# A change to a kernel

A Trainium2 kernel in Tile. Each change is traced through the code before it is run; then its result is given, and at the end why.

## The inputs

From the reference program:

~~~python
D_MODEL = 1024
BATCH = 1
SEQ = 512
DEPTH = 2
CHUNK = 64
Q_BLOCK = 128
PLE_DIM = 256
RMS_EPS = 1e-6
SB_HEADS = 8
SB_HEAD_DIM = 64
SB_WIDTH = SB_HEADS * SB_HEAD_DIM
DA_HEADS = 4
DA_HEAD_DIM = 64
DA_V_DIM = 2 * DA_HEAD_DIM
DA_QK_WIDTH = DA_HEADS * 2 * DA_HEAD_DIM
DA_WIDTH = DA_HEADS * DA_V_DIM
ROPE_THETA = 500000.0
ROPE_DIM = DA_HEAD_DIM // 4
N_GROUPS = 4
EXPERTS_PER_GROUP = 8
N_EXPERTS = N_GROUPS * EXPERTS_PER_GROUP
TOP_K = 2
EXPERT_HIDDEN = 256
MOE_BLOCK = 256
IN_SIZES = (SB_WIDTH, SB_WIDTH, SB_WIDTH, DA_QK_WIDTH, DA_QK_WIDTH, DA_WIDTH, D_MODEL, D_MODEL)
IN_WIDTH = sum(IN_SIZES)
IN_OFFSETS = tuple(int(o) for o in np.cumsum(IN_SIZES)[:-1])
DEPTH_2 = 1
EPS = 1e-6
D_FF = 2816
MLA_HEADS = 8
MLA_Q_RANK = 384
MLA_KV_RANK = 256
MLA_NOPE = 64
MLA_ROPE = 32
MLA_V = 64
MLA_THETA = 10000.0
MLA_WIDTH = MLA_HEADS * MLA_V
DIL_HEADS = 8
DIL_HEAD_DIM = 64
DIL_PATTERNS = ((128, 1), (512, 4), (2048, 16))
DIL_WIDTH = DIL_HEADS * DIL_HEAD_DIM
def setup_inputs(seed=0):
    out = dict(first_inputs(seed))
    for name, value in second_inputs(seed + 1).items():
        if name != "x":
            out[name + "_2"] = value
    return out
def setup_inputs(seed=0):
    import zlib
    import numpy as np
    out = dict(_drawn_inputs(seed))
    spreads = {}
    factors = {'b_router_group': 3.806, 'g_ple': 4.359, 'q_norm_g_2': 6.069, 'ffn2_post_g_2': 3.583}
    for name, (base, spread) in spreads.items():
        noise = np.random.default_rng([zlib.crc32(name.encode()), seed]).standard_normal(out[name].shape)
        drawn = base * np.exp(spread * noise) if base else spread * noise
        out[name] = __import__('jax').numpy.asarray(drawn.astype(out[name].dtype))
    for name, factor in factors.items():
        out[name] = (out[name] * factor).astype(out[name].dtype)
    return out
~~~

## The kernel

This version passes the check below. Parts that the changes do not touch are left out, as marked.

~~~python
import math
from contextlib import ExitStack
from itertools import chain
import ml_dtypes
import numpy as np
import concourse.bass as bass
from concourse import mybir
F = mybir.dt.float32
R = mybir.dt.float32r
BF = mybir.dt.bfloat16
I32 = mybir.dt.int32
U32 = mybir.dt.uint32
AF = mybir.ActivationFunctionType
ALU = mybir.AluOpType
AX = mybir.AxisListType
S = 512
NT = 4
D = 1024
KT = 8
DEPTH = 2
EPS = 1e-6
NE = 32
CAP = 64
ROUNDS = S // CAP
NRAW, NMORE = 3, 2
NSPLIT, MSPLIT = 2, 3
NEGBIG = -1e30
BF16 = ml_dtypes.bfloat16
def _inv(theta, half):
    return (1.0 / (np.float32(theta) ** (np.arange(half, dtype=np.float32) / np.float32(half)))).astype(np.float32)
INV1 = (np.float32(500000.0) ** (-np.arange(0, 16, 2, dtype=np.float32) / np.float32(16))).astype(np.float32)
INV2 = _inv(500000.0, 8)
INVM = _inv(10000.0, 16)
def _cols(v):
    return np.ascontiguousarray(v.reshape(-1, 128).T)
def _stat(w, kt):
    m = w.shape[1] // 128
    return w.reshape(kt, 128, m, 128).transpose(2, 1, 0, 3).reshape(m, 128, kt * 128)
def _mov(w, kt):
    n = w.shape[1]
    return w.reshape(kt, 128, n).transpose(1, 0, 2).reshape(128, kt * n)
def _pair(a, b):
    return np.concatenate([a, b], axis=-1)
# ... lines 44 to 56 left out
    tiles = lambda a: a.reshape(NT, 128, S).transpose(1, 0, 2)
# ... lines 58 to 60 left out
def layouts(i):
# ... lines 62 to 67 left out
    vec, at = [], {}
    def col(name, v):
        c = _cols(v)
        at[name] = (sum(x.shape[1] for x in vec), c.shape[1])
        vec.append(c)
# ... lines 73 to 86 left out
    two = lambda t: t.reshape(-1, 2, 128, t.shape[2]).transpose(0, 2, 1, 3).reshape(-1, 128, 2 * t.shape[2])
# ... lines 88 to 108 left out
        ex.append(np.concatenate([gu, dn], axis=2).reshape(NE, 128, 3, 2048).transpose(0, 2, 1, 3))
# ... lines 110 to 134 left out
    return o, at
def weave(*parts):
    live = [[g, n, 0] for g, n in parts]
    while live:
        w = min(live, key=lambda w: (w[2] + 0.5) / w[1])
        w[2] += 1
        if next(w[0], live) is live:
            live.remove(w)
class Pool:
    def __init__(self, pool, bufs):
        self.pool, self.bufs = pool, bufs
    def tile(self, shape, dt, tag, name, bufs=1):
        return self.pool.tile(shape, dt, tag=tag, name=name, bufs=self.bufs.get(tag, bufs))
class Ahead:
    def __init__(self, b, gain=None, back=None, keep=None):
        self.b, self.gain, self.back, self.keep = b, gain, back, keep
        self.xs, self.xg, self.t = [], [], 0
    def tile(self, x, square=True, quick=False):
        b, nc, t = self.b, self.b.nc, self.t
        if self.gain is not None:
            g = b.g(self.gain)[:, t:t + 1]
            hi, lo = b.pair()
            if self.keep is None:
                if quick:
                    nc.vector.tensor_scalar(hi, x, g, None, op0=ALU.mult)
                else:
                    nc.scalar.activation(hi, x, AF.Copy, scale=g)
                nc.vector.scalar_tensor_tensor(lo, x, g, hi.bitcast(F), op0=ALU.mult, op1=ALU.subtract)
            else:
                f = self.keep.tile([128, S], F, tag="xg", name=b.name("xg"), bufs=KT)
                nc.vector.tensor_scalar(f, x, g, None, op0=ALU.mult)
                b.parts(f, hi, lo)
                self.xg.append(f)
            self.xs.append((hi, lo))
        if self.back is not None:
            nc.sync.dma_start(self.back[:, t], x)
        self.t += 1
        if square:
            self.square(t, x)
    def square(self, t, x):
        b, nc = self.b, self.b.nc
        if t == 0:
            self.sum = b.kp.tile([128, S], F, tag="ssq", name=b.name("ssq"), bufs=1)
            nc.scalar.activation(self.sum, x, AF.Square)
        else:
            sq = b.kp.tile([128, S], F, tag="ta", name=b.name("sq"), bufs=2)
            nc.scalar.activation(sq, x, AF.Square)
            if t == KT - 1:
                self.sums = [self.sum, sq]
            else:
                nc.vector.tensor_add(self.sum, self.sum, sq)
    def rstd(self):
        return self.b.rstd(self.sums, D)
class Store:
    def __init__(self, b, out):
        self.b, self.out, self.t = b, out, 0
    def square(self, t, x):
        pass
    def tile(self, x, square=True, quick=False):
        self.b.nc.sync.dma_start(self.out[:, self.t], x)
        self.t += 1
class Build:
    def __init__(self, tc, I, at, taps=None):
        self.tc, self.nc, self.I, self.at, self.taps = tc, tc.nc, I, at, taps
        self.ctx = ExitStack()
        self.uid = 0
        self.cp = self.ctx.enter_context(tc.tile_pool(name="const", bufs=1))
        self.pp = self.ctx.enter_context(tc.tile_pool(name="psum", bufs=1, space=bass.MemoryType.PSUM))
        self.used = [0] * 8
        self.banks(acc=2, s=3, t=3)
        self.dp = self.ctx.enter_context(tc.tile_pool(name="dram", bufs=1, space=bass.MemoryType.DRAM))
        self.xp = self.ctx.enter_context(tc.tile_pool(name="acts", bufs=1))
        self.wp = self.ctx.enter_context(tc.tile_pool(name="weights", bufs=1))
        self.kp = self.ctx.enter_context(tc.tile_pool(name="work", bufs=1))
        self.more, self.turn, self.sturn = None, 0, 0
# ... lines 210 to 212 left out
    def name(self, s):
        self.uid += 1
        return f"{s}_{self.uid}"
    def table(self, which):
        ins = self.nc.scalar.preload_act_table_set(which)
        for i in self.set_users:
            self.order(ins, i)
        if self.set_load is not None and not self.set_users:
            self.order(ins, self.set_load)
        self.set_users, self.set_load = [], ins
    def order(self, later, earlier):
        self.tc.add_manual_dep(later.ins, earlier.ins.name,
                               mybir.DependencyInfo(mybir.DependencyClass.NoSync, mybir.DependencyReason.DATA),
                               reason="table sets")
    def act(self, out, in_, func, **kw):
        ins = self.nc.scalar.activation(out, in_, func, **kw)
        self.order(ins, self.set_load)
        self.set_users.append(ins)
        return ins
    def tap(self, name, ap):
        if self.taps and name in self.taps:
            self.nc.sync.dma_start(self.taps[name], ap)
    def pool(self, ctx, name, side="left", **bufs):
        return Pool(ctx.enter_context(self.tc.tile_pool(name=self.name(name), bufs=1, side=side, reuse_waits="tile")), bufs)
    def xtile(self, name="x"):
        return self.xp.tile([128, S], F, tag="x", name=self.name(name), bufs=KT)
    def pair(self, name="xs"):
        return (self.xp.tile([128, S], R, tag="xh", name=self.name(name + "h"), bufs=KT),
                self.xp.tile([128, S], R, tag="xl", name=self.name(name + "l"), bufs=KT))
    def banks(self, **n):
        banks = iter(range(8))
        self.rings = {tag: [next(banks) for _ in range(k)] for tag, k in n.items()}
        self.rings["wide"] = self.rings["acc"] + self.rings["s"]
    def acc(self):
        return self.ps("wide" if self.wide else "acc")
    def ps(self, tag):
        bank = min(self.rings[tag], key=lambda i: self.used[i])
        self.used[bank] = max(self.used) + 1
        return self.pp.tile([128, 512], F, tag=f"bank{bank}", name=self.name(tag), bufs=1)
    def load(self, ap, ring=None):
# ... lines 253 to 257 left out
        if ring == "more" or (ring is None and self.more is not None and self.turn >= NRAW):
            t = self.more.tile([128, 2048], F, tag="more", name=self.name("more"), bufs=NMORE)
        else:
            t = self.wp.tile([128, 2048], F, tag="raw", name=self.name("raw"), bufs=NRAW)
# ... lines 262 to 264 left out
    def split(self, raw, c0, n, lo_eng=None):
        pool, bufs = self.wp, NSPLIT
        if self.more is not None:
            self.sturn = (self.sturn + 1) % (NSPLIT + MSPLIT)
            if self.sturn >= NSPLIT:
                pool, bufs = self.more, MSPLIT
        hi = pool.tile([128, 1024], R, tag="whi", name=self.name("whi"), bufs=bufs)
        lo = pool.tile([128, 1024], R, tag="wlo", name=self.name("wlo"), bufs=bufs)
        src = raw[:, c0:c0 + n]
        self.nc.scalar.copy(hi[:, :n], src)
        (lo_eng or self.nc.vector).tensor_sub(lo[:, :n], src, hi[:, :n].bitcast(F))
        return hi, lo
    def parts(self, src, hi, lo, hi_eng=None, lo_eng=None):
        if (hi_eng or self.nc.scalar) is self.nc.scalar:
            self.nc.scalar.copy(hi, src)
        else:
            hi_eng.tensor_copy(hi, src)
        (lo_eng or self.nc.vector).tensor_sub(lo, src, hi.bitcast(F))
    def mm3(self, out, wh, wl, xh, xl, first, last):
        mm = self.nc.tensor.matmul
        mm(out, wh, xh, start=first, stop=False)
        mm(out, wh, xl, start=False, stop=False)
        mm(out, wl, xh, start=False, stop=last)
    def constants(self):
        nc, cp = self.nc, self.cp
        T = lambda shape, dt, name: cp.tile(shape, dt, name=name)
        def ld(name, dt=F, once=False):
            ap = self.I[name]
            t = T(list(ap.shape), dt, "in_" + name) if not once else self.kp.tile([128, 512], F, tag="ta", name=name, bufs=2)
            t = t[:, :ap.shape[1]]
            (nc.scalar if name == "vec" else nc.sync).dma_start(t, ap)
            return t
# ... lines 297 to 300 left out
        self.identb, self.notbefore, self.later = kb[:, 0:128], kb[:, 128:256], kb[:, 256:384]
# ... lines 302 to 305 left out
        self.negtri, self.before = T([128, 128], R, "negtri"), T([128, 128], R, "before")
        self.negones, self.onesr = T([128, 128], R, "negones"), T([128, 128], R, "onesr")
# ... lines 308 to 312 left out
    def lambdas(self):
        nc = self.nc
        lam = self.kp.tile([128, 512], F, tag="ta", name="lam", bufs=2)
        nc.sync.dma_start(lam, self.I["lam"])
        for l in range(DEPTH):
# ... lines 318 to 320 left out
            sm = self.cp.tile([128, 2], F, name=f"lamsm{l}")
            nc.vector.tensor_reduce(sm, pr, axis=AX.X, op=ALU.add)
            self.act(sm, sm, AF.Exp)
            lm = self.cp.tile([128, 2], F, name=f"lam{l}")
# ... lines 325 to 328 left out
    def angles(self, name, pos, inv, sign, rows, tile):
        nc = self.nc
        ang, ps = tile(F), tile(I32)
# ... lines 332 to 340 left out
        d = self.dp.tile([128, 2, S], F, name=self.name("angles"))
# ... lines 342 to 344 left out
    def table_of(self, name, pool):
        t = pool.tile([128, 2, S], F, tag="tab" + name, name=self.name("tab"))
        self.nc.sync.dma_start(t, self.tabs[name])
        return t[:, 0], t[:, 1]
# ... lines 349 to 368 left out
    def g(self, name):
        a, n = self.at[name]
        return self.vec[:, a:a + n]
    def newton(self, m, shape):
        nc, pool = self.nc, self.kp
        i = pool.tile(shape, I32, tag="nwi", name=self.name("nwi"), bufs=2)
        y = pool.tile(shape, F, tag="nwy", name=self.name("nwy"), bufs=4)
        a = pool.tile(shape, F, tag="nwa", name=self.name("nwa"), bufs=2)
        nc.vector.tensor_scalar(i, m.bitcast(I32), 1, None, op0=ALU.arith_shift_right)
        V = nc.vector
        V.tensor_scalar(y.bitcast(I32), i, -1.0, float(0x5f374908), op0=ALU.mult, op1=ALU.add)
        V.scalar_tensor_tensor(a, y, -0.501 * 0.375, y, op0=ALU.mult, op1=ALU.mult)
        V.tensor_mul(a, a, m)
        V.scalar_tensor_tensor(y, a, 1.50187414 * 0.375, y, op0=ALU.add, op1=ALU.mult)
        V.scalar_tensor_tensor(a, y, 64 / 9, y, op0=ALU.mult, op1=ALU.mult)
        V.tensor_mul(a, a, m)
        V.scalar_tensor_tensor(a, a, -10 / 3, a, op0=ALU.add, op1=ALU.mult)
        V.scalar_tensor_tensor(y, a, 5.0, y, op0=ALU.add, op1=ALU.mult)
        return y
    def rstd(self, sums, n):
        nc, pool = self.nc, self.kp
        pm = self.ps("t")
        for i, ssum in enumerate(sums):
            for t in range(NT):
                nc.tensor.matmul(pm[:, t:t + 1], ssum[:, t * 128:(t + 1) * 128], self.ones[:, 0:1], start=(i == 0 and t == 0),
                                 stop=(i == len(sums) - 1), skip_group_check=True)
        m = pool.tile([128, NT], F, tag="rm", name=self.name("rm"), bufs=2)
        nc.vector.tensor_scalar(m, pm[:, 0:NT], 1.0 / n, EPS, op0=ALU.mult, op1=ALU.add)
        return self.newton(m, [128, NT])
    def spread(self, rcol, pool=None, tag="rb", scale=1.0):
        nc = self.nc
        pb = self.ps("t")
        for t in range(NT):
            nc.tensor.matmul(pb[:, t * 128:(t + 1) * 128], rcol[:, t:t + 1].to_broadcast([128, 128]), self.ident, start=True, stop=True)
        out = (pool or self.kp).tile([128, 512], F, tag=tag, name=self.name(tag), bufs=1 if pool else 2)
        nc.scalar.activation(out, pb, AF.Copy, scale=scale)
        return out
    def dense(self, acc, raw, c0, kt, xs, k0=0, first=True, last=True):
        done = 0
        while done < kt:
            n = min(kt - done, 8)
            wh, wl = self.pieces.pop((id(raw), c0), None) or self.split(raw, c0 + done * 128, n * 128)
            for j in range(n):
                k = done + j
                xh, xl = xs[k0 + k]
                s = slice(j * 128, (j + 1) * 128)
                self.mm3(acc, wh[:, s], wl[:, s], xh, xl, first and k == 0, last and k == kt - 1)
            done += n
    def both_dense(self, accs, raw, xs):
        ws = [self.pieces.pop((id(raw), i * 1024), None) or self.split(raw, i * 1024, 1024) for i in range(2)]
        for k in range(KT):
            for acc, (wh, wl) in zip(accs, ws):
                s = slice(k * 128, (k + 1) * 128)
                self.mm3(acc, wh[:, s], wl[:, s], *xs[k], k == 0, k == KT - 1)
    def to_tokens(self, acc, pool):
        nc = self.nc
        raw = pool.tile([128, 512], F, tag="tsp", name=self.name("raw2"), bufs=2)
        nc.scalar.copy(raw, acc)
        pt = self.ps("t")
        for t in range(NT):
            s = slice(t * 128, (t + 1) * 128)
            nc.tensor.transpose(pt[:, s], raw[:, s], self.ident)
        return pt
    def values(self, pt, rcol, hi, lo):
        nc = self.nc
        for t in range(NT):
            src = pt[:, t * 128:(t + 1) * 128]
            h, l = hi(t), lo(t)
            if len(h.shape) == 3:
                src = src.rearrange("p (a b) -> p a b", a=h.shape[1])
            nc.scalar.activation(h, src, AF.Copy, scale=rcol[:, t:t + 1])
            nc.vector.scalar_tensor_tensor(l, src, rcol[:, t:t + 1], h.bitcast(F), op0=ALU.mult, op1=ALU.subtract)
    def roped(self, acc, scale, rb, tab, pool, tag):
        nc = self.nc
        T = lambda t: pool.tile([128, 512], F, tag=t, name=self.name(t), bufs=3)
        f, c = T("tsp"), T("ta")
        nc.vector.scalar_tensor_tensor(f, acc, scale, rb, op0=ALU.mult, op1=ALU.mult)
        pb = self.ps("t")
        nc.tensor.matmul(pb, self.swap, f, start=True, stop=True)
        nc.gpsimd.tensor_mul(c, f, tab[0])
        nc.vector.tensor_mul(f, pb, tab[1])
        nc.vector.tensor_add(f, f, c)
        return self.both(f, pool, tag)
    def both(self, f, pool, tag):
        hi = pool.tile([128, 512], R, tag=tag + "h", name=self.name(tag + "h"), bufs=4)
        lo = pool.tile([128, 512], R, tag=tag + "l", name=self.name(tag + "l"), bufs=4)
        self.parts(f, hi, lo, lo_eng=self.nc.gpsimd)
        return hi, lo
    def stick(self, b, q, k, vs, h, pool, y, o):
        nc = self.nc
        (qh, ql), (kh, kl) = q, k
        p = slice(b, b + 64)
        sps = {}
        ws = {}
        for kt in reversed(range(NT)):
            c0 = kt * 128
            n = S - c0
            kk, qq = slice(c0, c0 + 128), slice(c0, S)
            z = self.ps("s")[:, :n]
            self.mm3(z, kh[p, kk], kl[p, kk], qh[p, qq], ql[p, qq], True, True)
            nc.tensor.matmul(z[:, 0:128], self.identb, self.notbefore, start=False, stop=True, skip_group_check=True)
            ta = pool.tile([128, 512], F, tag="ta", name=self.name("ta"), bufs=2)[:, :n]
            nc.scalar.activation(ta, z, AF.Abs)
            self.act(ta, ta, AF.Exp, scale=-1.0)
            self.act(ta, ta, AF.Ln, bias=1.0)
            sp = pool.tile([128, 512], F, tag="tsp", name=self.name("tsp"), bufs=2)[:, :n]
            nc.vector.scalar_tensor_tensor(sp, z, 0.0, ta, op0=ALU.max, op1=ALU.add)
            sh = pool.tile([128, n], R, tag=f"sph{kt}", name=self.name("sph"), bufs=1)
            sl = pool.tile([128, n], R, tag=f"spl{kt}", name=self.name("spl"), bufs=1)
            self.parts(sp, sh, sl, hi_eng=nc.vector)
            sps[kt] = (sh, sl)
            mm = nc.tensor.matmul
            for x in (sh, sl):
                mm(z, self.negtri, x, start=False, stop=(kt == NT - 1 and x is sl), skip_group_check=True)
            for k2 in range(kt + 1, NT):
                for x in sps[k2]:
                    mm(z[:, (k2 - kt) * 128:], self.negones, x, start=False, stop=(k2 == NT - 1 and x is sps[k2][1]),
                       skip_group_check=True)
            w = pool.tile([128, 512], F, tag="tw", name=self.name("tw"), bufs=2)[:, :n]
            self.act(w, z, AF.Exp)
            if not o:
                o.append(self.ps("o"))
            mm(o[0][p, c0:], vs[kt][:, h * 64:(h + 1) * 64], w, start=(kt == NT - 1), stop=(kt == 0), skip_group_check=True)
            if kt == 0:
                o.append(b)
                if len(o) == 3:
                    nc.scalar.copy(y, o[0])
            yield
    def differential(self, q, k, vs, lam, gs, pool, y):
        nc = self.nc
        mm = nc.tensor.matmul
        (qh, ql), (kh, kl) = q, k
        at = [pool.tile([128, 512], F, tag="u", name=self.name("at"), bufs=12) for _ in range(NT)]
        for qt in range(NT):
            n = 128 * (qt + 1)
            qq = slice(qt * 128, n)
            es = []
            st = pool.tile([128, 4], F, tag="dst", name=self.name("dst"), bufs=3)
            for m in range(2):
                p = slice(m * 64, m * 64 + 64)
                s = self.ps("s")[:, :n]
                self.mm3(s, qh[p, qq], ql[p, qq], kh[p, :n], kl[p, :n], True, True)
                mm(s[:, n - 128:], self.identb, self.later, start=False, stop=True, skip_group_check=True)
                nc.vector.tensor_reduce(st[:, m:m + 1], s, axis=AX.X, op=ALU.max, negate=True)
                e = pool.tile([128, 512], F, tag="ta", name=self.name("ta"), bufs=2)[:, :n]
                self.act(e, s, AF.Exp, bias=st[:, m:m + 1], accum_out=st[:, 2 + m:3 + m])
                es.append(e)
            rs = pool.tile([128, 2], F, tag="drs", name=self.name("drs"), bufs=2)
            nc.vector.reciprocal(rs, st[:, 2:4])
            nc.vector.tensor_mul(rs[:, 1:2], rs[:, 1:2], lam)
            nc.vector.tensor_scalar(es[1], es[1], rs[:, 1:2], None, op0=ALU.mult)
            a = pool.tile([128, 512], F, tag="tsp", name=self.name("tsp"), bufs=2)[:, :n]
            nc.vector.scalar_tensor_tensor(a, es[0], rs[:, 0:1], es[1], op0=ALU.mult, op1=ALU.add)
            pt = self.ps("t")
            for kt in range(qt + 1):
                nc.tensor.transpose(pt[:, kt * 128:(kt + 1) * 128], a[:, kt * 128:(kt + 1) * 128], self.ident)
            for kt in range(qt + 1):
                nc.scalar.copy(at[kt][:, qq], pt[:, kt * 128:(kt + 1) * 128])
            yield
        o = self.ps("t")
        for kt in range(NT):
            c = slice(kt * 128, S)
            mm(o[:, c], vs[kt], at[kt][:, c], start=(kt == 0), stop=(kt == NT - 1), skip_group_check=True)
        of = pool.tile([128, 512], F, tag="tw", name=self.name("tw"), bufs=2)
        nc.scalar.copy(of, o)
        sq = pool.tile([128, 512], F, tag="ta", name=self.name("ta"), bufs=2)
        nc.scalar.activation(sq, of, AF.Square)
        r = self.rstd([sq], 128)
        rb = self.spread(r, pool, "rbsub")
        nc.vector.scalar_tensor_tensor(y, of, gs, rb, op0=ALU.mult, op1=ALU.mult)
    def merge(self, ya, yb, back, pool, gates, branches, tile_of, rb, bias=None):
        nc = self.nc
        ys = []
        for src in (ya, yb):
            for m in range(4):
                hi = pool.tile([128, S], R, tag="yh", name=self.name("yh"), bufs=8)
                lo = pool.tile([128, S], R, tag="yl", name=self.name("yl"), bufs=8)
                self.parts(src[m], hi, lo)
                ys.append((hi, lo))
        x = [self.xtile() for _ in range(KT)]
# ... lines 549 to 553 left out
        for m in range(KT):
# ... lines 555 to 557 left out
            t = []
            for i, yy in enumerate((ys[:4], ys[4:])):
                acc = tile_of(ga, i)
                g = self.sigmoid_of(acc, rb, pool, None if bias is None else bias[:, i * KT + m:i * KT + m + 1])
                acc2 = self.acc()
                self.dense(acc2, br, (m % 2) * 1024 + i * 512, 4, yy)
# ... lines 564 to 566 left out
            hi = pool.tile([128, S], R, tag="mgh", name=self.name("mgh"), bufs=KT)
            lo = pool.tile([128, S], R, tag="mgl", name=self.name("mgl"), bufs=KT)
            self.parts(t[0], hi, lo)
            merged.append((hi, lo))
        return x, merged
    def mixer1(self, l, pre, back):
        nc, tc = self.nc, self.tc
        with ExitStack() as c0:
          with ExitStack() as c:
            pool = self.pool(c, "mix", ta=3, tsp=4, tw=2, **{f"sp{i}{k}": 2 for i in "hl" for k in range(NT)})
            W = self.I["w_in"][l]
# ... lines 578 to 580 left out
            def tile_of(raw, half):
                acc = self.acc()
                self.dense(acc, raw, half * 1024, KT, xs)
                return acc
            U = lambda: pool.tile([128, 512], F, tag="u", name=self.name("u"), bufs=12)
            def values(c0, vs):
                vs += [U() for _ in range(NT)]
                for m in range(4):
                    if m % 2 == 0:
                        raw = self.load(W[c0 + m // 2])
                    pt = self.to_tokens(tile_of(raw, m % 2), pool)
                    for t in range(NT):
                        nc.scalar.activation(vs[t][:, m * 128:(m + 1) * 128], pt[:, t * 128:(t + 1) * 128], AF.Copy,
                                             scale=r[:, t:t + 1])
                    yield
            va, vb = [], []
            weave((values(0, va), 4))
            if l == 0:
                self.table("silu_and_others")
                self.angles("1", "pos", 0, 2, 3, lambda dt: pool.tile([128, 512], dt, tag="u", name=self.name("an"), bufs=12))
            self.table("natural_log_exp_and_others")
            if l == 0:
                self.lambdas()
            ya = [self.xtile("ya") for _ in range(4)]
            yb = [self.xtile("yb") for _ in range(4)]
            gs = pool.tile([128, 1], F, tag="gs", name=self.name("gs"), bufs=1)
            nc.vector.tensor_scalar(gs, self.g(f"g_subln{l}"), 1.0 - (0.8 - 0.6 * math.exp(-0.3 * l)), None, op0=ALU.mult)
            qks, qk2s, tab = {}, {}, []
            def queries(m):
                raw = self.load(W[2 + m])
                qk = qks[m] = []
                for i, sc in enumerate((0.125, 1.0)):
                    acc = tile_of(raw, i)
                    f = pool.tile([128, 512], F, tag="tsp", name=self.name("qkf"), bufs=2)
                    nc.vector.scalar_tensor_tensor(f, acc, sc, rb, op0=ALU.mult, op1=ALU.mult)
                    qk.append(self.both(f, pool, "qk"))
                    yield
                if m == 0:
                    tab.extend(self.table_of("1", pool))
                    yield from values(10, vb)
                raw = self.load(W[6 + m])
                qk = qk2s[m] = []
                for i, sc in enumerate((0.125, 1.0)):
                    qk.append(self.roped(tile_of(raw, i), sc, rb, tab, pool, "rk"))
                    yield
            self.banks(acc=2, s=4, t=1, o=1)
            weave((queries(0), 8))
            for m in range(4):
                ms = slice(m * 128, (m + 1) * 128)
                o = []
                parts = [(self.stick(64 * i, *qks[m], va, 2 * m + i, pool, ya[m], o), 4) for i in range(2)]
                parts.append((self.differential(*qk2s[m], [v[:, ms] for v in vb], self.lam[l], gs, pool, yb[m]), 4))
                if m < 3:
                    parts.append((queries(m + 1), 4))
                weave(*parts)
          self.banks(acc=2, s=3, t=3)
          nxt = self.before_experts(l)
          with ExitStack() as c:
            pool = self.pool(c, "br")
            x, merged = self.merge(ya, yb, back, pool, lambda m: self.load(W[12 + m]), lambda m: self.load(self.I["w_br"][l, m]),
                                   tile_of, rb)
            for m in range(KT):
# ... lines 643 to 647 left out
                nxt.tile(x[m])
            self.wide = False
        return x, nxt
    def before_experts(self, l):
        nc = self.nc
        V = nc.vector
        self.ce = ExitStack()
        early = self.pool(self.ce, "early", "right")
        B = lambda shape, dt, tag, bufs=1: early.tile(shape, dt, tag=tag, name=self.name(tag), bufs=bufs)
# ... lines 657 to 666 left out
    def moe(self, l, x, pre, nxt):
        with ExitStack() as c:
            self.more = self.pool(c, "more")
            self.turn = -1
            with ExitStack() as c2:
                gates, rows = self.experts(l, pre, c2)
            emb = self.embed(l, c)
            pre = Ahead(self, f"g_ple{l}")
            self.combine(x, gates, rows, pre)
            self.ple(l, x, emb, pre, nxt)
            self.more = None
        return x
    def experts(self, l, pre, c):
        nc, tc = self.nc, self.tc
        mm = nc.tensor.matmul
        V = nc.vector
        W = self.I["w_ex"]
        pool = self.pool(c, "tok")
        P = lambda shape, dt, tag, bufs=1: pool.tile(shape, dt, tag=tag, name=self.name(tag), bufs=bufs)
        gates = self.kp.tile([128, 2, NT], F, tag="gates", name=self.name("gates"), bufs=1)
        wr, fold36 = self.router
        xg, xs = pre.xg, pre.xs
        with ExitStack() as c2:
            late = self.pool(c2, "late")
            T = lambda shape, dt, tag, bufs=1: late.tile(shape, dt, tag=tag, name=self.name(tag), bufs=bufs)
# ... lines 692 to 694 left out
            for t in range(KT):
                mm(pl, wr[:, t], xs[t][0], start=(t == 0), stop=False)
                mm(pl, wr[:, t], xs[t][1], start=False, stop=(t == KT - 1))
            lf = T([128, S], F, "lf")
            nc.scalar.copy(lf, pl)
            pt = self.ps("t")
            for t in range(NT):
                mm(pt[:, t * 36:(t + 1) * 36], lf[0:72, t * 128:(t + 1) * 128], fold36[0:72], start=True, stop=True)
            L = T([128, NT, 36], F, "L")
            for t in range(NT):
                V.scalar_tensor_tensor(L[:, t], pt[:, t * 36:(t + 1) * 36], r[:, t:t + 1], self.brt[:, l * 36:(l + 1) * 36],
                                       op0=ALU.mult, op1=ALU.add)
            G, E = L[:, :, 0:4], L[:, :, 4:36]
            ramp = T([128, 36], F, "ramp")
# ... lines 709 to 714 left out
            def first(src, n, ra, mx, tag):
                V.tensor_reduce(mx, src, axis=AX.X, op=ALU.max)
                o = T([128, NT, n], F, tag)
                V.tensor_tensor(o, src, cur(mx, n), op=ALU.is_equal)
                V.tensor_mul(o, o, row(ra))
                V.tensor_reduce(st[:, 7], o, axis=AX.X, op=ALU.max)
                V.tensor_tensor(o, o, cur(st[:, 7], n), op=ALU.is_equal)
                return o
# ... lines 723 to 779 left out
        rows = self.dp.tile([2 * S, D], F, name=self.name("rows"))
        ep = self.pool(c, "exp")
        P = lambda shape, dt, tag, bufs=1: ep.tile(shape, dt, tag=tag, name=self.name(tag), bufs=bufs)
# ... lines 783 to 790 left out
        def gather(n, rk):
# ... lines 792 to 796 left out
            xe = [self.xp.tile([128, n, 128], R, tag=tags[0], name=self.name("xe"), bufs=KT) for k in range(KT)]
# ... lines 798 to 813 left out
            return oh, xe, steps()
        def expert(xe, raws, hs, y, act):
            acc = self.ps("acc")
            for k in range(KT):
# ... lines 818 to 841 left out
        def places(oh, i, col, n):
            pi = self.ps("t")
            for t in range(NT):
                mm(pi[:, 0:2], oh[:, t, i:i + 2].rearrange("p e s -> p (e s)"), col(t), start=(t == 0), stop=(t == NT - 1))
            idx = P([128, 1], I32, "idx", 3)
            for j in range(n):
                ss = slice(j * CAP, (j + 1) * CAP)
                V.tensor_scalar(idx[ss], pi[ss, j:j + 1], -1.0, 4096.0, op0=ALU.mult, op1=ALU.add)
            return idx
        def scatter(y, idx):
            n = y.shape[0]
            s = nc.gpsimd.indirect_dma_start(out=rows, out_offset=bass.IndirectOffsetOnAxis(ap=idx[0:n, :1], axis=0),
                                             in_=y, in_offset=None, bounds_check=2 * S - 1, oob_is_err=False)
            for o in scat:
                tc.declare_no_dep(s.ins, o.ins, reason="each slot has a row of its own")
            scat.append(s)
        GR = 4
# ... lines 859 to 881 left out
        for _ in nxt[2]:
# ... lines 883 to 899 left out
    def combine(self, x, gates, rows, nxt):
        nc = self.nc
        mm = nc.tensor.matmul
        with ExitStack() as c:
            pool = self.pool(c, "comb")
            dg = pool.tile([128, NT, 2, 128], F, tag="dgg", name=self.name("dgg"))
# ... lines 906 to 908 left out
            for t in range(NT):
                yt = pool.tile([128, 2, D], F, tag="yt", name=self.name("yt"), bufs=3)
                nc.sync.dma_start(yt, rows[t * 256:(t + 1) * 256].rearrange("(p k) d -> p k d", k=2))
                for half in range(2):
# ... lines 913 to 921 left out
                    if t == NT - 1:
                        for j in range(4):
                            nxt.tile(x[half * 4 + j])
    def kept(self):
        return self.dp.tile([128, KT, S], F, name=self.name("back"))
    def sigmoid_of(self, acc, rb, pool, bias=None):
        g = pool.tile([128, S], F, tag="tg", name=self.name("tg"), bufs=4)
        self.nc.vector.tensor_mul(g, acc, rb)
        if bias is None:
            self.act(g, g, AF.Sigmoid)
        else:
            self.act(g, g, AF.Sigmoid, bias=bias)
        return g
    def embed(self, l, c):
# ... lines 936 to 938 left out
        ps = []
        for t in range(2):
            pf = pool.tile([128, S], F, tag="pf", name=self.name("pf"), bufs=2)
            nc.sync.dma_start(pf, self.I["pT"][l, :, t])
            hi = pool.tile([128, S], R, tag="ph", name=self.name("ph"), bufs=2)
            lo = pool.tile([128, S], R, tag="pl", name=self.name("pl"), bufs=2)
# ... lines 945 to 947 left out
        for m in range(KT):
            acc = self.acc()
            self.dense(acc, pw, m * 256, 2, ps)
            e = pool.tile([128, S], F, tag="emb", name=self.name("emb"), bufs=KT)
# ... lines 952 to 955 left out
    def ple(self, l, x, emb, pre, nxt):
        nc = self.nc
        with ExitStack() as c:
# ... lines 959 to 962 left out
            for m in range(KT):
# ... lines 964 to 968 left out
                nxt.tile(x[m])
            self.wide = False
    def final_norm(self, x, pre, nxt):
        rb = self.spread(pre.rstd())
        g = self.g("g_final")
        for t in range(KT):
            self.nc.vector.scalar_tensor_tensor(x[t], x[t], g[:, t:t + 1], rb, op0=ALU.mult, op1=ALU.mult)
            nxt.tile(x[t])
    def post_norm(self, x, f, pre, gname, half, nxt):
        nc = self.nc
        rb = self.spread(pre.rstd(), scale=0.5 if half else 1.0)
        g = self.g(gname)
        for t in range(KT):
            nc.vector.scalar_tensor_tensor(f[t], f[t], g[:, t:t + 1], rb, op0=ALU.mult, op1=ALU.mult)
            (nc.gpsimd if t % 2 == 0 and t else nc.vector).tensor_add(x[t], x[t], f[t])
            nxt.tile(x[t], False, t < 2)
        for t in range(KT):
            nxt.square(t, x[t])
    def ffn(self, x, n, pre, nxt):
        nc = self.nc
        V = nc.vector
        NH = 22
        with ExitStack() as c:
# ... lines 992 to 997 left out
            for m in range(NH):
# ... lines 999 to 1005 left out
                a = self.kp.tile([128, S], F, tag="ta", name=self.name("a"), bufs=2)
# ... lines 1007 to 1010 left out
                hi = pool.tile([128, S], R, tag="hh", name=self.name("hh"), bufs=NH)
                lo = pool.tile([128, S], R, tag="hl", name=self.name("hl"), bufs=NH)
                self.parts(a, hi, lo)
                hs.append((hi, lo))
            if n == "ffn1":
                for a in (("m", "pos_2", 5, 6, None), ("2", "pos_2", 1, 2, 3)):
                    self.angles(*a, lambda dt: pool.tile([128, 512], dt, tag="an", name=self.name("an"), bufs=5))
            fs, sums = [], Ahead(self)
            for m in range(KT):
# ... lines 1020 to 1023 left out
                f = self.xp.tile([128, S], F, tag="xh", name=self.name("f"), bufs=KT)
# ... lines 1025 to 1029 left out
    def softmax_head(self, q, k, rows, vst, h, scale, pool, y, yb, cnt=None, neg=None):
        nc = self.nc
        V = nc.vector
        mm = nc.tensor.matmul
        (qh, ql), (kh, kl) = q, k
        T = lambda shape, dt, tag, bufs: pool.tile(shape, dt, tag=tag, name=self.name(tag), bufs=bufs)
# ... lines 1036 to 1073 left out
    def mixer2(self, pre, back, nxt):
        nc, tc = self.nc, self.tc
        V = nc.vector
        with ExitStack() as c0:
          xs = pre.xs
          with ExitStack() as c:
# ... lines 1080 to 1083 left out
            T = lambda shape, dt, tag, bufs: pool.tile(shape, dt, tag=tag, name=self.name(tag), bufs=bufs)
            M = lambda shape, dt, tag, bufs: mla.tile(shape, dt, tag=tag, name=self.name(tag), bufs=bufs)
            MK = lambda shape, dt, tag, bufs: mlak.tile(shape, dt, tag=tag, name=self.name(tag), bufs=bufs)
            U = lambda shape: T(shape, R, "u", 8)
# ... lines 1088 to 1090 left out
            def tile_of(raw, half):
                acc = self.acc()
                self.dense(acc, raw, half * 1024, KT, xs)
                return acc
            cs, norms = {}, {}
            for m in range(6):
# ... lines 1097 to 1104 left out
                if m != 2:
# ... lines 1106 to 1108 left out
                    if t == 0:
                        ssq = self.kp.tile([128, S], F, tag="ssq", name=self.name("ssq"), bufs=1)
# ... lines 1111 to 1115 left out
                    hi, lo = (M([128, S], R, "cs", 6) if m > 2 else self.xp.tile([128, S], R, tag="x", name=self.name("cs"), bufs=KT)
# ... lines 1117 to 1138 left out
            def store(pt, rc, vst, m):
                self.values(pt, rc, lambda t: vst[t][m // 2][:, 2 * (m % 2):2 * (m % 2) + 2, 0:64],
                            lambda t: vst[t][m // 2][:, 2 * (m % 2):2 * (m % 2) + 2, 64:128])
# ... lines 1142 to 1149 left out
            def split96(f, A=T):
                hi, lo = A([128, S], R, "qkh", 4), A([128, S], R, "qkl", 4)
                self.parts(f[r96], hi[r96], lo[r96], lo_eng=nc.gpsimd)
                return hi, lo
            def queries(m):
                acck = self.acc()
                self.dense(acck, ukv, m * 256, 2, cs["kv"])
                yield
                for i in range(2):
                    h = 2 * m + i
                    kf = T([128, S], F, "tsp", 3)
                    p = slice(64 * i, 64 * i + 64)
                    V.tensor_mul(kf[0:64], acck[p], rkb[p])
                    nc.gpsimd.tensor_copy(kf[64:96], kr[64:96])
                    ks[h] = split96(kf, MK)
                    acc = self.acc()
                    self.dense(acc, uq[h // 4], (h % 4) * 384, 3, cs["q"])
                    yield
                    qf = T([128, S], F, "tsp", 3)
                    V.tensor_mul(qf, acc, rqb)
                    t1 = T([128, S], F, "ta", 3)
                    nc.gpsimd.tensor_mul(t1[64:96], qf[96:128], sinr[96:128])
                    V.tensor_mul(qf[64:96], qf[64:96], cosr[64:96])
                    V.tensor_add(qf[64:96], qf[64:96], t1[64:96])
                    qs[h] = split96(qf)
                    yield
            def head(h):
                return self.softmax_head(qs[h], ks[h], r96, vst, h, 96 ** -0.5, pool, oa[h // 2], 64 * (h % 2)), 4
# ... lines 1178 to 1184 left out
            M = lambda shape, dt, tag, bufs: dil.tile(shape, dt, tag=tag, name=self.name(tag), bufs=bufs)
# ... lines 1186 to 1189 left out
            def values():
                for m in range(4):
                    if m % 2 == 0:
                        raw = self.load(self.I["m_d"][4 + m // 2])
                    store(self.to_tokens(tile_of(raw, m % 2), pool), r, vst2, m)
                    yield
            def queries2(m):
                raw = self.load(self.I["m_d"][m])
                qk = qks[m] = []
                for i, sc in enumerate((0.125, 1.0)):
                    qk.append(self.roped(tile_of(raw, i), sc, rb, tab, pool, "qk"))
                    yield
            def head2(m, i):
                return self.softmax_head(*qks[m], slice(64 * i, 64 * i + 64), vst2, 2 * m + i, 1.0, pool, ob[m], 64 * i,
                                         cnt, neg), 4
# ... lines 1205 to 1207 left out
            M2 = lambda shape, dt, tag, bufs: dil2.tile(shape, dt, tag=tag, name=self.name(tag), bufs=bufs)
# ... lines 1209 to 1217 left out
          with ExitStack() as c:
# ... lines 1219 to 1222 left out
            for m in range(KT):
# ... lines 1224 to 1227 left out
                f = self.xp.tile([128, S], F, tag="xh", name=self.name("f"), bufs=KT)
# ... lines 1229 to 1234 left out
def program(tc, I, O, at, taps=None, stop=None):
    b = Build(tc, I, at, taps)
    nc = tc.nc
    with b.ctx:
# ... lines 1239 to 1249 left out
        def begin(pre):
            for t in range(KT):
                pre.tile(x[t], False)
            for t in range(KT):
                pre.square(t, x[t])
            return pre
        def second(x, pre):
            back = b.kept()
            nxt = Ahead(b, "mix_pre_g", back)
            b.ffn(x, "ffn1", pre, nxt)
            pre = Ahead(b, "ffn2_pre_g")
            x = b.mixer2(nxt, back, pre)
            b.ffn(x, "ffn2", pre, Store(b, O["out"]))
# ... lines 1263 to 1283 left out
def kernel(**inputs):
# ... lines 1285 to 1287 left out
    lay, at = layouts({k: np.asarray(v) for k, v in inputs.items()})
    nc = bacc.Bacc("TRN2", target_bir_lowering=False, num_devices=1)
    I = {k: nc.dram_tensor(f"in_{k}_dram", v.shape, mybir.dt.from_np(v.dtype), kind="ExternalInput").ap()
         for k, v in lay.items()}
    O = {"out": nc.dram_tensor("out_0_dram", (128, KT, S), F, kind="ExternalOutput").ap()}
# ... lines 1293 to 1298 left out
~~~

## The check

Each version is built for the chip and then run in the instruction-level simulator with its race detector on. The run must end, and the outputs must be finite and agree with the reference within bounds. A version can fail by a data race, a semaphore race, a deadlock, NaN or inf, wrong values, a read of memory that it has not written, or a refusal by the build. The simulator fills memory that was never written with NaN and refuses most reads of bytes that still belong to an earlier tile. Tile gives a tile its slot at its first write; tiles of one tag take their slots in the order in which the code first writes them, while other ready work may be reordered; a deadlock over slots is found when the kernel is built.

## Change 1, to the kernel above

~~~diff
--- before.py
+++ after.py
@@ -454,45 +454,55 @@
         lo = pool.tile([128, 512], R, tag=tag + "l", name=self.name(tag + "l"), bufs=4)
         self.parts(f, hi, lo, lo_eng=self.nc.gpsimd)
         return hi, lo
-    def stick(self, b, q, k, vs, h, pool, y, o):
-        nc = self.nc
+    def sticks(self, q, k, vs, m, pool, y):
+        nc = self.nc
+        mm = nc.tensor.matmul
         (qh, ql), (kh, kl) = q, k
-        p = slice(b, b + 64)
+        o = self.ps("o")
+        heads = range(2)
+        rows = [slice(64 * h, 64 * h + 64) for h in heads]
         sps = {}
-        ws = {}
-        for kt in reversed(range(NT)):
-            c0 = kt * 128
-            n = S - c0
-            kk, qq = slice(c0, c0 + 128), slice(c0, S)
-            z = self.ps("s")[:, :n]
-            self.mm3(z, kh[p, kk], kl[p, kk], qh[p, qq], ql[p, qq], True, True)
-            nc.tensor.matmul(z[:, 0:128], self.identb, self.notbefore, start=False, stop=True, skip_group_check=True)
-            ta = pool.tile([128, 512], F, tag="ta", name=self.name("ta"), bufs=2)[:, :n]
-            nc.scalar.activation(ta, z, AF.Abs)
-            self.act(ta, ta, AF.Exp, scale=-1.0)
-            self.act(ta, ta, AF.Ln, bias=1.0)
-            sp = pool.tile([128, 512], F, tag="tsp", name=self.name("tsp"), bufs=2)[:, :n]
-            nc.vector.scalar_tensor_tensor(sp, z, 0.0, ta, op0=ALU.max, op1=ALU.add)
-            sh = pool.tile([128, n], R, tag=f"sph{kt}", name=self.name("sph"), bufs=1)
-            sl = pool.tile([128, n], R, tag=f"spl{kt}", name=self.name("spl"), bufs=1)
-            self.parts(sp, sh, sl, hi_eng=nc.vector)
-            sps[kt] = (sh, sl)
-            mm = nc.tensor.matmul
-            for x in (sh, sl):
-                mm(z, self.negtri, x, start=False, stop=(kt == NT - 1 and x is sl), skip_group_check=True)
-            for k2 in range(kt + 1, NT):
-                for x in sps[k2]:
-                    mm(z[:, (k2 - kt) * 128:], self.negones, x, start=False, stop=(k2 == NT - 1 and x is sps[k2][1]),
-                       skip_group_check=True)
-            w = pool.tile([128, 512], F, tag="tw", name=self.name("tw"), bufs=2)[:, :n]
-            self.act(w, z, AF.Exp)
-            if not o:
-                o.append(self.ps("o"))
-            mm(o[0][p, c0:], vs[kt][:, h * 64:(h + 1) * 64], w, start=(kt == NT - 1), stop=(kt == 0), skip_group_check=True)
-            if kt == 0:
-                o.append(b)
-                if len(o) == 3:
-                    nc.scalar.copy(y, o[0])
+        for kts in ((3, 2), (1,), (0,)):
+            at, w = {}, 0
+            for kt in kts:
+                at[kt] = slice(w, w + S - kt * 128)
+                w = at[kt].stop
+            zs = [self.ps("s")[:, :w] for _ in heads]
+            for kt, c in at.items():
+                kk, qq = slice(kt * 128, kt * 128 + 128), slice(kt * 128, S)
+                for i, (a, b) in enumerate(((kh, qh), (kh, ql), (kl, qh))):
+                    for p, z in zip(rows, zs):
+                        mm(z[:, c], a[p, kk], b[p, qq], start=(i + c.start == 0), stop=False, skip_group_check=True)
+                for z in zs:
+                    mm(z[:, c.start:c.start + 128], self.identb, self.notbefore, start=False, stop=True, skip_group_check=True)
+            es = []
+            for h, z in enumerate(zs):
+                ta = pool.tile([128, 512], F, tag="ta", name=self.name("ta"), bufs=2)[:, :w]
+                nc.scalar.activation(ta, z, AF.Abs)
+                self.act(ta, ta, AF.Exp, scale=-1.0)
+                self.act(ta, ta, AF.Ln, bias=1.0)
+                sp = pool.tile([128, 512], F, tag="tsp", name=self.name("tsp"), bufs=2)[:, :w]
+                nc.vector.scalar_tensor_tensor(sp, z, 0.0, ta, op0=ALU.max, op1=ALU.add)
+                sh = pool.tile([128, w], R, tag=f"sph{kts[-1]}", name=self.name("sph"), bufs=2)
+                sl = pool.tile([128, w], R, tag=f"spl{kts[-1]}", name=self.name("spl"), bufs=2)
+                self.parts(sp, sh, sl, hi_eng=nc.vector)
+                for x in (sh, sl):
+                    mm(z, self.negtri, x, start=False, stop=True, skip_group_check=True)
+                for kt, c in at.items():
+                    for k2 in range(kt + 1, NT):
+                        for x in sps[h, k2]:
+                            mm(z[:, c.start + (k2 - kt) * 128:c.stop], self.negones, x, start=False, stop=True,
+                               skip_group_check=True)
+                    sps[h, kt] = sh[:, c], sl[:, c]
+                e = pool.tile([128, 512], F, tag="tw", name=self.name("tw"), bufs=2)[:, :w]
+                self.act(e, z, AF.Exp)
+                es.append(e)
+            for kt, c in at.items():
+                for h, p in enumerate(rows):
+                    v = vs[kt][:, (2 * m + h) * 64:(2 * m + h + 1) * 64]
+                    mm(o[p, kt * 128:], v, es[h][:, c], start=(kt == NT - 1), stop=(kt == 0), skip_group_check=True)
+            if kts[0] == 0:
+                nc.scalar.copy(y, o)
             yield
     def differential(self, q, k, vs, lam, gs, pool, y):
         nc = self.nc
@@ -573,7 +583,7 @@
         nc, tc = self.nc, self.tc
         with ExitStack() as c0:
           with ExitStack() as c:
-            pool = self.pool(c, "mix", ta=3, tsp=4, tw=2, **{f"sp{i}{k}": 2 for i in "hl" for k in range(NT)})
+            pool = self.pool(c, "mix", ta=3, tsp=4, tw=2, **{f"sp{i}{k}": 2 for i in "hl" for k in range(3)})
             W = self.I["w_in"][l]
             xs = pre.xs
             r = pre.rstd()
@@ -627,8 +637,7 @@
             weave((queries(0), 8))
             for m in range(4):
                 ms = slice(m * 128, (m + 1) * 128)
-                o = []
-                parts = [(self.stick(64 * i, *qks[m], va, 2 * m + i, pool, ya[m], o), 4) for i in range(2)]
+                parts = [(self.sticks(*qks[m], va, m, pool, ya[m]), 3)]
                 parts.append((self.differential(*qk2s[m], [v[:, ms] for v in vb], self.lam[l], gs, pool, yb[m]), 4))
                 if m < 3:
                     parts.append((queries(m + 1), 4))
~~~

### Trace

1. The diff, in order.
   - `stick`, one generator per head, becomes `sticks`, one per pair of heads. The "o" bank is taken by `o = self.ps("o")` at its first step.
   - The loop over kt 3, 2, 1, 0 becomes `for kts in ((3, 2), (1,), (0,))`. Key tiles 3 and 2 share one "s" bank side by side, and `zs` holds two banks, one per head.
   - Score matmuls alternate heads. Their start flag is `i + c.start == 0`.
   - Tags: "ta", "tsp" and "tw" are shared as before. `sph{kts[-1]}` and `spl{kts[-1]}` now have width w.
   - The negones matmuls use column slices of shared tiles, keyed `sps[h, kt]`.
   - The value matmuls move to the end of each group, and `y` is copied when `kts[0] == 0`.
   - The pool's buffer table covers k in range(3). The caller passes one part of weight 3.

2. Shapes of the groups. Group (3, 2): `at[3]` = 0:128 and `at[2]` = 128:384, so w = 384. Group (1,): 0:384. Group (0,): 0:512. Queries `qq` have 128, 256, 384 and 512 columns for kt = 3, 2, 1, 0, each equal to its slice. At most 512 fp32 columns is one 2 KiB bank, so every output fits.

3. Does the second key tile of the shared bank start cleanly? For kt = 3, i = 0 the flag is `start=True` on `z[:, 0:128]`, all 128 partitions. The Trainium skill's PSUM page says this clears the written bits of the whole 2 KiB bank over the quadrants written, here all four. For kt = 2, i = 0, `i + c.start` is 128, so start is False. Columns 128:384 have clear bits, so this matmul overwrites and sets them; i = 1 and 2 accumulate. A second start would have cleared the bits of columns 0:128 before negtri accumulates there, and none is issued. Each head has its own bank and its own start, because `for p, z in zip(rows, zs)` is the innermost loop.

4. Could the kt = 2 matmul overtake the start, since their columns are disjoint? Tile tracks dependencies by bank and keeps two TensorE instructions on one tensor's bank in queue order. `rstd` rests on the same order: only its t = 0 matmul starts, and columns 1 to 3 are disjoint. The TensorE page says matmuls start and complete in program order. The clear comes first.

5. Do two row tiles meet in one bank? Head 0 contracts partitions 0-63 into `zs[0]`, head 1 partitions 64-127 into `zs[1]`. `ps("s")` picks the least-used bank and marks it, so successive calls on the four-bank ring give different banks. Inside one z, every score matmul has the same row tile. The identb matmul uses all 128 rows, so it occupies those rows too and follows in order. No bank receives two different half-array row tiles.

6. Stop flags. In group (3, 2), columns 256:384 receive no `stop=True` before `AF.Abs` reads them. The old code likewise read z by Exp after a final non-stop negtri matmul over columns 0:128 for kt < 3, where the last stopping negones covered only `z[:, (3 - kt) * 128:]`. Such reads therefore pass the checks under `skip_group_check=True`. On the chip `last_mm` has no effect, so the numbers do not depend on it either.

7. Mask and cumulative terms. notbefore goes to `c.start:c.start + 128`: 0:128 for kt = 3 and 128:256 for kt = 2, the diagonal query blocks. Negtri over all w columns acts per column, contracting the 128 keys of whichever tile that column belongs to, so one matmul serves both.
   Negones, kt = 2, k2 = 3: destination 256:384, 128 columns; source `sps[h, 3]` = `sh[:, 0:128]`. Query 384 sits at 128 + 128 = 256, which matches.
   kt = 1: k2 = 2 writes 128:384 from 256 columns; k2 = 3 writes 256:384 from 128.
   kt = 0: k2 = 1 writes 128:512 from 384; k2 = 2 writes 256:512 from 256; k2 = 3 writes 384:512 from 128.
   Is `sps[h, 3]` defined before kt = 2 reads it? The dict iterates 3 then 2, and the assignment ends trip 3, so it is.

8. Score products: pairs (kh, qh), (kh, ql), (kl, qh) equal the three of `mm3`. No term is lost or doubled.

9. Value matmuls. kt = 3 writes `o[p, 384:]` from `es[h][:, 0:128]` with start; kt = 2 writes `o[p, 256:]` from 128:384 without. Columns 256:384 were cleared by the start and are overwritten; 384:512 accumulate. kt = 1 and kt = 0 extend likewise to column 0. Head 0's start clears quadrants 0-1, head 1's quadrants 2-3, so neither disturbs the other. Head index `(2 * m + h) * 64` equals the old `h * 64` with h = 2m + i. All of o is written before `nc.scalar.copy(y, o)`.

10. Do the tw slots block? There are two. Both es tiles live until the value matmuls of the same step, and no yield separates them. The next step's first e needs the previous step's value matmuls, which precede it in code and depend on nothing later. `differential` takes "tw" once, between steps, and frees it through its own `y`. No cycle forms.

11. sph and spl. Each of tags sph2, sph1, sph0 is taken twice per m, with two slots each. Head 0's sph2 and head 1's sph2 both stay live until the kt = 0 negones; the next claim is at m + 1, after `weave` has run everything. Three tags of 384, 384 and 512 columns sum to 1280, as 128 + 256 + 384 + 512 did. Space does not change.

12. ta, tsp and PSUM rings. ta (3 slots) and tsp (4): each sticks tile is consumed within its head's trip before the next is claimed. `differential` holds two ta within one step and frees them there. The "s" ring has four banks, and every z is released in the step that takes it. The "o" bank's former tile is released by the previous copy, earlier in code.

13. Generator accounting. `sticks` yields three times against weight 3; the fourth `next` returns the sentinel and the part is removed. `y` is filled before the third yield. Call order `*qks[m], va, m, pool, ya[m]` matches the signature. `qks[m + 1]` uses the two other slots of four, as before.

14. negtri and negones with sh, sl stay float32r, and the slices of sh, sl start at multiples of 512 bytes; e and v stay float32. GpSimd gains no operand. Parts of `mixer1` are left out, but its printed lines hold the only visible caller.

15. Forecast. No fault survives. The riskiest new access is the unstarted kt = 2 matmul into columns 128:384; `start=(i + c.start == 0)` with the bank-wide clear closes it. The version is expected to pass.

Verdict before the run: it passes the check (chance of passing: 90 in 100).

### Result

The version passed the check.

## Why change 1 passed

A near version failed with a data race:

~~~text
PsumBankConflict: PSUM bank conflict (core 0): PE WRITE(s_140_746) and the earlier PE WRITE(s_140_746) both use PSUM bank 5, partitions 0-31, and nothing orders them: the earlier instruction is PE instruction #336 and engine PE is only synchronized with PE instructions through #308. PSUM collision: two Tensor Engine matmuls from different row tiles (stationary operands at SBUF partitions 0 and 64, tiling mode 64x128) write the same PSUM bank quadrant (partitions 0-127 and 0-127) without ordering. The PE array runs different row tiles of one tiling mode concurrently; on trn2 this is NRT error 1004 (PSUM_COLLISION) at 4 or more fp32 columns per matmul and silently wrong sums at 1-2 columns.
[cut]
~~~

From that version to this one (the hunks that bear on the fault; 4 others are left out):

~~~diff
--- before.py
+++ after.py
@@ -460,18 +460,22 @@
         (qh, ql), (kh, kl) = q, k
         o = self.ps("o")
+        heads = range(2)
+        rows = [slice(64 * h, 64 * h + 64) for h in heads]
         sps = {}
-        for kt in reversed(range(NT)):
-            c0 = kt * 128
-            n = S - c0
-            kk, qq = slice(c0, c0 + 128), slice(c0, S)
-            for heads in ((0, 1),) if n <= 256 else ((0,), (1,)):
-                w = len(heads) * n
-                z = self.ps("s")[:, :w]
-                cols = {h: slice(i * n, i * n + n) for i, h in enumerate(heads)}
-                for h, c in cols.items():
-                    p = slice(64 * h, 64 * h + 64)
-                    for i, (a, b) in enumerate(((kh, qh), (kh, ql), (kl, qh))):
-                        mm(z[:, c], a[p, kk], b[p, qq], start=(i == 0 and c.start == 0), stop=False, skip_group_check=True)
+        for kts in ((3, 2), (1,), (0,)):
+            at, w = {}, 0
+            for kt in kts:
+                at[kt] = slice(w, w + S - kt * 128)
+                w = at[kt].stop
+            zs = [self.ps("s")[:, :w] for _ in heads]
+            for kt, c in at.items():
+                kk, qq = slice(kt * 128, kt * 128 + 128), slice(kt * 128, S)
+                for i, (a, b) in enumerate(((kh, qh), (kh, ql), (kl, qh))):
+                    for p, z in zip(rows, zs):
+                        mm(z[:, c], a[p, kk], b[p, qq], start=(i + c.start == 0), stop=False, skip_group_check=True)
+                for z in zs:
                     mm(z[:, c.start:c.start + 128], self.identb, self.notbefore, start=False, stop=True, skip_group_check=True)
+            es = []
+            for h, z in enumerate(zs):
                 ta = pool.tile([128, 512], F, tag="ta", name=self.name("ta"), bufs=2)[:, :w]
                 nc.scalar.activation(ta, z, AF.Abs)
@@ -507,23 +513,12 @@
             n = 128 * (qt + 1)
             qq = slice(qt * 128, n)
-            es, ss = [], []
+            es = []
             st = pool.tile([128, 4], F, tag="dst", name=self.name("dst"), bufs=3)
-            share = n <= 256
             for m in range(2):
                 p = slice(m * 64, m * 64 + 64)
-                i = share * m
-                if not i:
-                    bank = self.ps("s")
-                s = bank[:, i * n:(i + 1) * n]
-                for j, (a, b) in enumerate(((qh, kh), (qh, kl), (ql, kh))):
-                    mm(s, a[p, qq], b[p, :n], start=(i + j == 0), stop=False, skip_group_check=True)
+                s = self.ps("s")[:, :n]
+                self.mm3(s, qh[p, qq], ql[p, qq], kh[p, :n], kl[p, :n], True, True)
                 mm(s[:, n - 128:], self.identb, self.later, start=False, stop=True, skip_group_check=True)
-                if not share:
-                    nc.vector.tensor_reduce(st[:, m:m + 1], s, axis=AX.X, op=ALU.max, negate=True)
-                elif m:
-                    nc.vector.tensor_reduce(st[:, 0:2], bank[:, :2 * n].rearrange("p (m n) -> p m n", m=2), axis=AX.X,
-                                            op=ALU.max, negate=True)
-                ss.append(s)
-            for m, s in enumerate(ss):
+                nc.vector.tensor_reduce(st[:, m:m + 1], s, axis=AX.X, op=ALU.max, negate=True)
                 e = pool.tile([128, 512], F, tag="ta", name=self.name("ta"), bufs=2)[:, :n]
                 self.act(e, s, AF.Exp, bias=st[:, m:m + 1], accum_out=st[:, 2 + m:3 + m])
~~~

The place most easily broken is a score bank. The heads' operands sit at partitions 0-63 and 64-127, so their score matmuls are different row tiles. A skill page says different row tiles may not access one PSUM bank at the same time, and that software must order them. Here `zs = [self.ps("s")[:, :w] for _ in heads]` with `for p, z in zip(rows, zs)` gives each head its own bank. The tiles that share a bank, kt = 3 and kt = 2, use the same rows. The one bank-wide start, `start=(i + c.start == 0)`, comes first, so kt = 2 overwrites cleared columns.

Where `n <= 256`, the near version put both heads side by side: `z = self.ps("s")[:, :w]` with `w = len(heads) * n`. The message names two PE writes to one "s" tile in bank 5, stationary operands at partitions 0 and 64, unordered. The near `differential` did the same with `bank[:, i * n:(i + 1) * n]`, and the message does not say which of the two sites it met; the printed lines fit both. This version keeps `s = self.ps("s")[:, :n]` there. In both near sites a matmul with `self.identb` stood between the two halves, yet the message reports no ordering. The simulator pass itself settles nothing about the chip.

The trace in hindsight. The forecast was right. Step 5 decided it: it asked whether two row tiles meet in one bank and closed it with one bank per head. Steps 3 and 4 closed the other main risk, the shared start.

Step 12's "previous copy" holds only for m > 0: by the printed `self.banks` calls, the bank that serves "o" at m = 0 was a "t" bank before, and its last tile is released by that tile's own readers. Recounted: w = 384, 384, 512; negones targets 256:384 for kt = 2 and 128:512, 256:512, 384:512 for kt = 0; 384 + 384 + 512 = 1280 columns.

The result settles step 6's doubt on stop flags, which leaned on the earlier passing code, for this checker only. Step 4 rested on queue order between matmuls on one bank, sound because both use the same rows. Step 14 noted that parts of `mixer1` are left out.

To carry over. When attention scores are packed to share a PSUM bank, check the start partitions of the operands of every matmul into that bank: key tiles of one head may share it, while heads at partitions 0 and 64 are different row tiles and, where they write the same bank quadrant in one tiling mode, need separate banks or an explicit ordering.
